# A change to a kernel

A Trainium2 kernel in raw Bass. Each change is traced through the code before it is run; then its result is given, and at the end why.

## The inputs

From the reference program:

~~~python
D_MODEL = 2048
BATCH = 1
SEQ = 256
DEPTH = 1
SSM_WIDTH = D_MODEL // 2
SSM_GROUP = 16
SSM_GROUPS = SSM_WIDTH // SSM_GROUP
SSM_STATE = 64
DT_MIN = 0.001
DT_MAX = 0.1
ATTN_HEADS = 8
HEAD_DIM = 128
ATTN_WIDTH = ATTN_HEADS * HEAD_DIM
MOBA_BLOCK = 256
MOBA_TOPK = 3
Q_BLOCK = 128
REL_BUCKETS = 32
REL_MAX_DIST = 128
D_FF = 4 * D_MODEL
N_MOD = 6
EPS = 1e-6
NEG_INF = -1e30
IN_WIDTH = SSM_WIDTH + 3 * ATTN_WIDTH + 2 * D_MODEL
NSA_WIDTH = D_MODEL // 2
NSA_HEADS = NSA_WIDTH // HEAD_DIM
NSA_KV_HEADS = max(1, NSA_HEADS // 4)
NSA_GROUP = NSA_HEADS // NSA_KV_HEADS
CMP_LEN = 32
CMP_STRIDE = 16
SLC_LEN = 64
N_SELECT = 16
FORCED_SCORE = 1e4
WINDOW = 512
WIN_BLOCK = 128
SLC_Q_CHUNK = 32
RNN_WIDTH = D_MODEL - NSA_WIDTH
RNN_BLOCKS = RNN_WIDTH // HEAD_DIM
RNN_BLOCK_DIM = RNN_WIDTH // RNN_BLOCKS
CONV_WIDTH = 4
LRU_C = 8.0
PEER_HEADS = 8
PEER_KEYS = 128
PEER_EXPERTS = PEER_KEYS * PEER_KEYS
PEER_TOPK = 16
PEER_DQ = 256
PEER_TOK_CHUNK = 128
ROPE_THETA = 10000.0
def setup_inputs(seed=0):
    out = dict(first_inputs(seed))
    for name, value in second_inputs(seed + 1).items():
        if name != "x":
            out[name + "_2"] = value
    return out
def setup_inputs(seed=0):
    import zlib
    import numpy as np
    out = dict(_drawn_inputs(seed))
    spreads = {}
    factors = {'rel_bias': 3.039,
     'norm_mix_g': 8.0,
     'ssm_a_re': 64.0,
     'ssm_a_im': 64.0,
     'ssm_log_dt': 64.0,
     'ssm_b_re': 64.0,
     'ssm_b_im': 64.0,
     'ssm_c_re': 64.0,
     'ssm_c_im': 64.0,
     'b_glu': 8.0,
     'norm_mlp_g': 5.101,
     'norm_mix_g_2': 6.627,
     'norm_ffn_g_2': 28.847,
     'q_norm_g_2': 8.0,
     'k_norm_g_2': 8.0,
     'cmp_pe_k_2': 185.983,
     'cmp_pe_v_2': 90.723,
     'gate_b_2': 6.156,
     'conv_b_2': 5.11,
     'lru_ba_2': 8.0,
     'lru_bi_2': 5.716,
     'out_g_attn_2': 58.659,
     'out_g_rnn_2': 67.644}
    for name, (base, spread) in spreads.items():
        noise = np.random.default_rng([zlib.crc32(name.encode()), seed]).standard_normal(out[name].shape)
        drawn = base * np.exp(spread * noise) if base else spread * noise
        out[name] = jnp.asarray(drawn.astype(out[name].dtype))
    for name, factor in factors.items():
        out[name] = (out[name] * factor).astype(out[name].dtype)
    return out
~~~

## The kernel

This version passes the check below. Parts that the changes do not touch are left out, as marked.

~~~python
from contextlib import ExitStack
import numpy as np
import concourse.bass as bass
from concourse import mybir
F32 = mybir.dt.float32
F32R = mybir.dt.float32r
I32 = mybir.dt.int32
U32 = mybir.dt.uint32
ALU = mybir.AluOpType
ACT = mybir.ActivationFunctionType
AX = mybir.AxisListType
P = 128
T = 256
D = 2048
DC = D // P
EPS = 1e-6
# ... lines 17 to 19 left out
    at = 0
# ... lines 21 to 33 left out
RAW, HI, AHEAD = 6, 4, 3
PAN = {}
def _panels():
    at = 0
# ... lines 38 to 42 left out
        PAN[name] = at
# ... lines 44 to 48 left out
def _heads():
    at = PAN["qkv"]
    for h in range(8):
# ... lines 52 to 56 left out
        if h == 0:
            first = at
# ... lines 59 to 64 left out
def _second():
    at = PAN["xr"]
    for first, n in ((0, 16), (34, 8), (32, 1), (66, 2), (33, 1), (68, 16), (58, 8), (42, 16), (16, 16)):
# ... lines 68 to 74 stand in the diff
class Chain:
    def __init__(self, engine, semaphore):
        self.engine, self.semaphore, self.n = engine, semaphore, 0
    def __call__(self, instruction, wait=True):
# ... lines 79 to 82 left out
    def wait(self):
        self.engine.wait_ge(self.semaphore, self.n)
GRP = {}
FREED = []
def _groups():
    at, count = 0, {"a": 0, "d": 0, "f": 0}
# ... lines 89 to 94 left out
        GRP[name] = at
# ... lines 96 to 99 left out
_groups()
def head_group(h):
    return GRP["head0"] if h == 0 else GRP["heads"] + 3 * (h - 1)
# ... lines 103 to 108 stand in the diff
def in2_panel(n):
    for name, first, count in (("xg", 29, 8), ("ksw", 21, 8), ("gl", 20, 1), ("q", 13, 7), ("q0", 12, 1), ("kv", 8, 4)):
        if n >= first:
            return PAN[name] + 2 * (n - first)
# ... lines 113 to 117 left out
N2 = 32
PICKS = 128
# ... lines 120 to 143 left out
    before = [r for r in range(q) if PLACES[r] == PLACES[q]]
    return STEPS[before[-1]][:2] if before else None
PARTS = ((0, 0, 2), (0, 2, 5), (0, 5, 8), (1, 0, 2), (1, 2, 4), (1, 4, 6), (1, 6, 8))
# ... lines 147 to 167 left out
    at = 0
# ... lines 169 to 171 left out
    return at
CONSTS = _consts()
SEMS = """
# ... lines 175 to 181 stand in the diff
"""
def constants():
    out = np.zeros((P, CONSTS), np.float32)
    def put(name, value):
        at, n = CON[name]
# ... lines 187 to 201 left out
    add, mul = np.zeros((P, 2, 16), np.float32), np.zeros((P, 2, 16), np.float32)
# ... lines 203 to 221 left out
def build(nc, a):
    ctx = ExitStack()
    with ctx:
        def sb(name, shape, dt=F32):
            return ctx.enter_context(nc.sbuf_tensor(name, shape, dt))
# ... lines 227 to 229 left out
        ones = sb("ones", [P, P])
        mod = sb("mod", [P, 12 * DC])
        gain = sb("gain", [P, DC])
        rstd = sb("rstd", [P, 2, T])
        csil = sb("csil", [P, 2, DC])
        sg = sb("sg", [P, 4, T])
        mix = sb("mix", [P, 2, T])
        stat = sb("stat", [P, 5, 32])
        sp4 = sb("sp4", [P, 8])
        gate_t = sb("gate_t", [P, 2, 24])
        kcn = sb("kcn", [P, 32])
        kcn2 = sb("kcn2", [P, 32])
        kcr = sb("kcr", [P, 2, 32])
        vcx = sb("vcx", [P, 32])
        cs = sb("cs", [P, 3, 16])
        with ExitStack() as over:
            raws_r = over.enter_context(nc.sbuf_tensor("raws_r", [P, RAW, 8, P], F32R))
        w_lo = [raws_r[:, i, :, :] for i in range(RAW)]
# ... lines 248 to 255 left out
        w_hi = [sb(f"w_hi{i}", [P, 8, P], F32R) for i in range(HI)]
        opa_both = sb("opa_both", [P, DC, 2, T], F32R)
        opa_hi, opa_lo = opa_both[:, :, 0, :], opa_both[:, :, 1, :]
        acts = sb("acts", [P, 32, T])
        tmp = acts[:, 16:32, :]
        with ExitStack() as early:
            def es(name, shape, dt=F32):
                return early.enter_context(nc.sbuf_tensor(name, shape, dt))
# ... lines 264 to 268 left out
        idx_t = sb("idx_t", [P, 2 * PICKS], I32)
        with ExitStack() as over_b:
            wide_b = over_b.enter_context(nc.sbuf_tensor("wide_b", [P, 4, D], F32))
        opb_both = sb("opb_both", [P, DC, 2, T], F32R)
        opb_hi, opb_lo = opb_both[:, :, 0, :], opb_both[:, :, 1, :]
        def flat(ap):
            return ap.rearrange("p a t -> p (a t)")
# ... lines 276 to 278 left out
        c_x = flat(acts[:, 24:32, :]).rearrange("p (r g m) -> p r g m", r=2, g=32)
        ssm_flat = ssm_w[:, :, :, :, :].rearrange("p a b c t -> p (a b c t)")
        b_x = ssm_flat[:, 0:2048].rearrange("p (r g m) -> p r g m", r=2, g=32)
# ... lines 282 to 288 stand in the diff
        ab_tmp = a_raws[:, 2:4, :].rearrange("p r (g m) -> p r g m", g=32)
        ca_x = a_acc[:, 0:2, :].rearrange("p r (g m) -> p r g m", g=32)
        ab_t = a_acc[:, 2:4, :].rearrange("p r (j s) -> p r j s", j=8)
# ... lines 292 to 297 left out
        acc16 = a_acc[:, :, :].rearrange("p h (c t) -> p (h c) t", t=T)
        raw16 = a_raws[:, :, :].rearrange("p h (c t) -> p (h c) t", t=T)
        u_buf, r_buf = raw16[:, 0:8, :], raw16[:, 8:16, :]
        i_buf, q_buf = acts[:, 20:28, :], acc16[:, 5:13, :]
        def square_of(i):
# ... lines 303 to 313 stand in the diff
        score = flat(acts[:, 16:32, :]).rearrange("p (u k) -> p u k", u=32)
        p_acc = [flat(acts[:, 16 + 8 * c:24 + 8 * c, :]) for c in range(2)]
        top_v = flat(raw16[:, 0:2, :]).rearrange("p (u k) -> p u k", u=32)
        top_i = flat(raw16[:, 2:4, :]).rearrange("p (u k) -> p u k", u=32)
        top_u = top_i.bitcast(U32)
        top_f = flat(raw16[:, 4:6, :]).rearrange("p (u k) -> p u k", u=32)
# ... lines 320 to 328 left out
        ps = ctx.enter_context(nc.psum_tensor("ps", [P, 8, 512], F32))
        S = {n: ctx.enter_context(nc.semaphore("s_" + n)) for n in SEMS.split()}
# ... lines 331 to 333 left out
        def col(name, j=0, n=1):
            at = COL[name][0] + j
            return cols[:, at:at + n]
# ... lines 337 to 339 left out
        ident = cst("ident")
# ... lines 341 to 344 left out
        UNITS = 16
        mean2, rs2 = [mix[:, :, :], sg[:, 0:2, :]], [rstd[:, :, :], sg[:, 2:4, :]]
        def modcol(v, n=DC, j=0):
            return mod[:, v * DC + j:v * DC + j + n]
        def wait_freed(engine, group):
            name, count = FREED[group]
            engine.wait_ge(S[name], count)
# ... lines 352 to 413 left out
        def _(pe):
            def mm(out, lhs, rhs, start, stop):
                return nc.tensor.matmul(out, lhs, rhs, start=start, stop=stop)
# ... lines 417 to 441 left out
            def linear(p0, g0, rhs, groups=16, ready=None, beat=None, swapped=False, sums=None, between=None,
                       both=None):
                def half(j, x):
                    if both is not None:
                        wide_panel(halves(p0, j, swapped)[x], j % 4, both, 8 * x, x == 0, x == 1,
                                   ready if j == 0 else None)
                        return
                    panel(halves(p0, j, swapped)[x], ps[:, j % 4, 0:T], rhs, 8 * x, x == 0, x == 1,
                          ready if j == 0 else None)
                for j in range(groups):
                    if g0 + j >= 4:
                        wait_freed(pe, g0 + j - 4)
                    half(j, 0)
                    if not (swapped and j < 4):
                        half(j, 1)
                    elif j == 3:
                        for i in range(4):
                            half(i, 1)
                    if between:
                        between(j)
                    if beat is not None and (beat + j) % BEATS == 0:
                        ada_sums(2 + (beat + j) // BEATS)
                    if sums and (j >= 5 if swapped else j >= 2):
                        for k in range(4) if swapped and j == 5 else (j - 2,):
                            sums(k)
                if sums:
                    sums(groups - 2)
                    sums(groups - 1).then_inc(S["ss"], 1)
            def plain_sums(base):
                def add(k):
                    pe.wait_ge(S["sq"], base + k + 1)
                    return mm(ps[:, 6, 0:T], ones[:, :], tmp[:, k, :], k == 0, k == DC - 1)
                return add
# ... lines 475 to 556 left out
            def drive(j):
                if j:
                    pe.wait_ge(S["wdone"], j)
                for r in range(2):
                    for i in range(4):
                        rows = slice(32 * i, 32 * i + 32)
                        out = ps[:, 4 + i, r * N_CHUNK:(r + 1) * N_CHUNK]
                        mm(out, ab_t[rows, r, j, :], u_even[j][rows], True, False)
                        m = mm(out, b_t[rows, r, j, :], u_odd[j][rows], False, True)
                m.then_inc(S["vmm"], 1)
# ... lines 567 to 697 left out
            linear(PAN["out"], GRP["out"], opa, ready=("op", 16, 4), beat=0, swapped=True, sums=plain_sums(4),
                   both=opa_both)
            for q in range(4):
                linear(PAN["ff"] + 64 * q, GRP[f"ff1_{q}"], opa, ready=("op", 20, 2), beat=16 + 32 * q, swapped=q == 0,
                       both=opa_both)
# ... lines 703 to 706 left out
            def part(n, x):
# ... lines 708 to 713 left out
            def recurrent(r):
                p = PAN[f"lru{r}"]
                pe.wait_ge(S["lo"], p + 1)
                if r == 1:
                    pe.wait_ge(S["lsig"], 8)
# ... lines 719 to 724 left out
            def square_sums(i):
                pe.wait_ge(S["zsq"], i + 1)
                mm(ps[:, 4 + i % 2, :], ones[:, :], flat(square_of(i)), True, True).then_inc(S["zss"], 1)
            def swap_pair(k):
                pe.wait_ge(S["zy"], k + 1)
# ... lines 730 to 745 stand in the diff
            pe.wait_ge(S["uop"], 1)
            recurrent(0)
# ... lines 748 to 750 left out
            pe.wait_ge(S["lsig"], 16)
            mm(ps[:, 6, :], cst("swap"), flat(acts[:, 8:10, :]), True, True).then_inc(S["zsw"], 1)
# ... lines 753 to 766 left out
            pe.wait_ge(S["zmean"], 2)
            square_sums(3)
            pe.wait_ge(S["zrot"], 2)
            swap_pair(2)
            pe.wait_ge(S["blkd"], 1)
            pe.wait_ge(S["zmean"], 3)
            compress(0)
            pe.wait_ge(S["zrot"], 3)
            swap_pair(3)
# ... lines 776 to 791 stand in the diff
            for qc in range(2):
                m = nc.tensor.transpose(ps[:, 6, qc * P:(qc + 1) * P], acc16[:, 4, qc * P:(qc + 1) * P], ident)
# ... lines 794 to 800 left out
            pe.wait_ge(S["kcd"], 1)
            pe.wait_ge(S["vctc"], 1)
            pe.wait_ge(S["zrot"], 5)
# ... lines 804 to 832 left out
            def attend(n):
# ... lines 834 to 839 left out
                if 5 <= n < N2 + 5:
# ... lines 841 to 851 left out
                    m.then_inc(S["pv"], 1)
            for i in range(12):
                part(31 + i // 2, i % 2)
                if i == 0:
                    pe.wait_ge(S["ptct"], 4)
# ... lines 857 to 870 stand in the diff
                for b in range(4):
                    for k in range(4):
# ... lines 873 to 875 left out
            for x in range(2):
                p = PAN["keys"] + x
                pe.wait_ge(S["lo"], p + 1)
                for c in range(2):
                    for b in range(8):
# ... lines 881 to 885 left out
                        hi, lo = opb_hi[:, hp, c * P:(c + 1) * P], opb_lo[:, hp, c * P:(c + 1) * P]
# ... lines 887 to 909 left out
        def _(act):
            link = Chain(act, S["chain_a"])
            split_n = [0]
            def split_to(limit):
                for p in range(split_n[0], min(limit, PANELS)):
                    act.wait_ge(land[p % RAW], 16 * (BEFORE + p // RAW + 1))
                    if p >= HI:
                        act.wait_ge(S["panel"], p - HI + 1)
                    nc.scalar.activation(w_hi[p % HI][:, :, :].rearrange("p b n -> p (b n)"), raw[p % RAW],
                                         ACT.Copy).then_inc(S["hi"], 1)
                    split_n[0] = p + 1
# ... lines 921 to 928 left out
            def keep_up(p0, n, swapped=False, square=None):
                for j in range(n):
                    split_to(halves(p0, j, swapped)[1] + 1 + AHEAD)
                    if square and j:
                        square(j - 1)
                if square:
                    square(n - 1)
            def square_row(group):
                def put(k):
                    wait_freed(act, group + k)
                    nc.scalar.activation(tmp[:, k, :], x_res[:, k, :], ACT.Square).then_inc(S["sq"], 1)
                return put
            def square_twice(group):
                def put(k):
                    wait_freed(act, group + k)
                    nc.scalar.activation(tmp[:, k, :], x_res[:, k, :], ACT.Square).then_inc(S["sq"], 1)
                    nc.scalar.activation(acts[:, k, :], x_res[:, k, :], ACT.Square,
                                         scale=col("norm_final_g", k)).then_inc(S["sq"], 1)
                return put
            def inverse_root(out, x):
                link(nc.scalar.activation(out, x, ACT.Ln))
                return nc.scalar.activation(out, out, ACT.Exp, scale=-0.5)
# ... lines 951 to 957 left out
            def operand(n, shift):
                act.wait_ge(S["gn"], n + 1)
                for j in range(8):
                    act.wait_ge(S["nt"], 8 * n + j + 1)
                    for k in range(2 * j, 2 * j + 2):
                        link(nc.scalar.activation(tmp[:, k, :], tmp[:, k, :], ACT.Identity, bias=shift[:, k:k + 1],
                                                  scale=gain[:, k:k + 1]), wait=False)
                    link.wait()
                    s = slice(2 * j, 2 * j + 2)
                    nc.scalar.activation(opa_hi[:, s, :], tmp[:, s, :], ACT.Copy).then_inc(S["nh"], 1)
            def root(n, out, x):
# ... lines 969 to 988 stand in the diff
            act.wait_ge(S["ang"], 1)
            for k in range(2):
# ... lines 991 to 1102 left out
            def take_group(n):
                p = in2_panel(n)
                split_to(p + 2 + AHEAD)
                act.wait_ge(S["panel"], p + 2)
                place = IN2_PLACES[n] if n < 33 else None
                dst = acts[:, place, :] if place is not None else acc16[:, 4 if n == 20 else n - 33, :]
                A(dst, ps[:, in2_bank(n), 0:T], ACT.Copy).then_inc(S["freed_a"], 1)
# ... lines 1110 to 1150 left out
            take_group(20)
            wait_freed(act, GRP["in2"] + 20)
            A(acc16[:, 4, :], acc16[:, 4, :], ACT.Sigmoid, bias=col("gate_b_2")).then_inc(S["gsig"], 1)
# ... lines 1154 to 1165 stand in the diff
            pair_root(4)
            square(5)
            take_group(25)
            take_group(26)
            pair_root(5)
            take_group(27)
            act.wait_ge(S["cmx"], 1)
# ... lines 1173 to 1179 stand in the diff
                    ins = A(v_tok2[:, :, 2 * b + v, :], ps[:, 2 + 2 * b, 2 * v * P:2 * (v + 1) * P].rearrange(
                        "p (k d) -> p k d", k=2), ACT.Copy)
                ins.then_inc(S["vtc2"], 1)
            take_group(30)
            for b in range(4):
# ... lines 1185 to 1190 stand in the diff
                else:
# ... lines 1192 to 1211 stand in the diff
                done = halves(PAN["wq"], j, True)[1] + 1
                split_to(done + AHEAD)
                act.wait_ge(S["panel"], done)
                A(opb_hi[:, j, :], ps[:, j % 4, 0:T], ACT.Copy).then_inc(S["hid"], 1)
            split_to(PANELS)
            for b in range(8):
                act.wait_ge(S["hft"], b + 1)
                c = b // 4
                A(hf[c][:, (b % 4) * 512:(b % 4 + 1) * 512], ps[:, b, :], ACT.Copy).then_inc(S["hfc"], 1)
# ... lines 1221 to 1224 left out
            def soften(part):
                c, h0, h1 = PARTS[part]
# ... lines 1227 to 1231 left out
            for c in range(2):
# ... lines 1233 to 1235 left out
                for i, k in enumerate(BY_PE):
# ... lines 1237 to 1240 left out
                    A(mix[:, i % 2, 0:P], ident, ACT.Identity,
                      scale=dots_t[:, c * PICKS + k:c * PICKS + k + 1]).then_inc(S["diag"], 1)
# ... lines 1243 to 1329 left out
        def _(dve):
            link = Chain(dve, S["chain_v"])
            V = nc.vector
            TT, TS, STT = V.tensor_tensor, V.tensor_scalar, V.scalar_tensor_tensor
            rest_n = [0]
            def rest_to(limit):
                for p in range(rest_n[0], min(limit, PANELS)):
                    dve.wait_ge(S["hi"], p + 1)
                    TT(w_lo[p % RAW].rearrange("p b n -> p (b n)"), raw[p % RAW],
                       w_hi[p % HI][:, :, :].rearrange("p b n -> p (b n)").bitcast(F32),
                       ALU.subtract).then_inc(S["lo"], 1)
                    rest_n[0] = p + 1
# ... lines 1342 to 1405 left out
            def refine(r, mean):
                link(TT(mean, mean, r, ALU.mult))
                link(TT(mean, mean, r, ALU.mult))
                link(TS(mean, mean, -0.5, 1.5, ALU.mult, ALU.add))
                link(TT(r, r, mean, ALU.mult))
# ... lines 1411 to 1669 left out
            def add_gated(p0, gate, beat=None, swapped=False):
                for j in range(16):
                    done = halves(p0, j, swapped)[1] + 1
                    rest_to(done + AHEAD)
                    dve.wait_ge(S["panel"], done)
                    link(STT(x_res[:, j, :], ps[:, j % 4, 0:T], modcol(gate, 1, j), x_res[:, j, :], ALU.mult, ALU.add))
                    STT(x_res[:, j, :], ps[:, j % 4, T:2 * T], modcol(gate, 1, j), x_res[:, j, :], ALU.mult,
                        ALU.add).then_inc(S["freed_d"], 1)
                    if beat is not None:
                        on_beat(beat + j)
# ... lines 1680 to 1717 left out
            def conv(half):
# ... lines 1719 to 1730 left out
                ins = TT(opb_lo[:, d_, :], u_buf[:, s_, :], opb_hi[:, d_, :].bitcast(F32), ALU.subtract)
# ... lines 1732 to 1737 left out
            def rotate(c, bank, n, t):
                z = acts[:, c:c + 2, :]
                dve.wait_ge(S["zsw"], n + 1)
                link(TT(t, ps[:, bank, :].rearrange("p (a t) -> p a t", a=2), sinb, ALU.mult), wait=False)
                link(TT(z, z, cosb, ALU.mult))
                TT(z, z, t, ALU.add).then_inc(S["zrot"], 1)
            def turn_blocks(x, c0, pe_name):
                for g in range(2):
                    at = acts[:, c0 + g, :]
                    src = bass.AP(at.tensor, at.offset, [at.ap[0], [1, 32], [16, 15]])
                    dst = blk[x].rearrange("p (l m) -> p l m", m=30)[:, :, 15 * g:15 * g + 15]
# ... lines 1749 to 1756 stand in the diff
            def scale_pair(k):
                dve.wait_ge(S["zrs"], k + 1)
                refine(rs2[k % 2], mean2[k % 2])
                z = acts[:, PAIRS[k]:PAIRS[k] + 2, :]
                g = col("q_norm_g_2") if k < 4 else col("k_norm_g_2", k - 3)
                STT(z, z, g, rs2[k % 2], ALU.mult, ALU.mult).then_inc(S["zy"], 1)
            def turn_pair(k):
                if k >= 2:
# ... lines 1765 to 1789 stand in the diff
            conv(0)
            rest_to(kv + AHEAD)
            wait_freed(dve, GRP["in2"] + 7)
# ... lines 1793 to 1795 left out
            dve.wait_ge(S["zrot"], 1)
# ... lines 1797 to 1799 left out
            wait_freed(dve, GRP["in2"] + 11)
            turn_blocks(1, 14, "cmp_pe_v_2").then_inc(S["blkd"], 1)
# ... lines 1802 to 1841 stand in the diff
                S["kcd"], 1)
            dve.wait_ge(S["vctp"], 1)
            TS(vct[0:15], ps[0:15, 3, 0:2 * P].rearrange("p (g d) -> p g d", g=2), 1.0, None,
               ALU.mult).then_inc(S["vctc"], 1)
# ... lines 1846 to 1866 left out
            TT(pcx, pcx, cs[:, 0, :].unsqueeze(2).broadcast_to([P, 16, 15]), ALU.subtract).then_inc(S["cmx"], 1)
# ... lines 1868 to 1874 left out
            link(V.reciprocal(cs[:, 0, :], cs[:, 0, :]))
            dve.wait_ge(S["gtc"], 1)
            g0 = gate_t[:, :, :].rearrange("p c (h k) -> p h c k", k=3)[:, :, :, 0]
# ... lines 1878 to 1883 stand in the diff
            for i in range(12):
                rest_to(xg + 5 + i + AHEAD)
                for n in range(3 * i, 3 * i + 3):
# ... lines 1887 to 1915 stand in the diff
            for j in range(16):
                rest_to(halves(PAN["wq"], j, True)[1] + 1 + AHEAD)
                dve.wait_ge(S["hid"], 64 + j + 1)
                TT(opb_lo[:, j, :], ps[:, j % 4, 0:T], opb_hi[:, j, :].bitcast(F32), ALU.subtract).then_inc(
                    S["freed_d"], 1)
            def best16(units, src, values, indices):
                for r in range(2):
                    s8_ = slice(8 * r, 8 * r + 8)
                    for u in range(units):
                        link(V.max(values[:, u, s8_], src[:, u, :]), wait=False)
                    link.wait()
                    for u in range(units):
                        link(V.max_index(indices[:, u, s8_], values[:, u, s8_], src[:, u, :]), wait=False)
                    link.wait()
                    if r == 0:
                        for u in range(units):
                            link(V.match_replace(src[:, u, :], values[:, u, s8_], src[:, u, :], -3e38), wait=False)
# ... lines 1933 to 1951 stand in the diff
                    whole, part_f, out = dec[x][:, vs, :], dec[2 + x][:, vs, :], dec[4 + x][:, vs, :]
                    link(TS(whole.bitcast(I32), pick[:, vs, :].bitcast(I32), arg, None, op))
                    link(V.tensor_copy(part_f, whole.bitcast(I32)))
                    link(TT(hot, part_f.unsqueeze(3).broadcast_to(sh), iota.broadcast_to(sh), ALU.is_equal))
# ... lines 1956 to 1962 stand in the diff
                n, vs = h1 - h0, slice(8 * c + h0, 8 * c + h1)
                g3 = gsm_t.rearrange("p (u k) -> p u k", u=16)[:, vs, :]
                dve.wait_ge(S["gg"], part + 1)
# ... lines 1966 to 1972 left out
            def finish(c):
                for b in range(4):
                    dve.wait_ge(S["tout"], 4 * c + b + 1)
                    for k in range(4):
                        xs = x_res[:, 4 * b + k, c * P:(c + 1) * P]
                        ins = STT(xs, ps[:, 4 * c + b, k * P:(k + 1) * P], modcol(11, 1, 4 * b + k), xs, ALU.mult,
                                  ALU.add)
                        if k < 3:
                            link(ins, wait=False)
                        else:
                            link.wait()
                            ins.then_inc(S["xout"], 1)
            for c in range(2):
                for k in range(PICKS):
                    n, at = 2 * c * PICKS + k, c * PICKS + k
# ... lines 1988 to 1994 stand in the diff
                    V.tensor_tensor_reduce(gslot[n % SLOTS], gslot[n % SLOTS], hf[c], 1.0, 0.0, ALU.mult, ALU.add,
                                           dots_t[:, at:at + 1]).then_inc(S["used"], 1)
# ... lines 1997 to 2038 left out
    q, kc, vc, ks, vs, kw, vw, gl, xr, xg = np.split(
        w2, np.cumsum([1024, 256, 256, 256, 256, 256, 256, 24, 1024]), axis=1)
# ... lines 2041 to 2057 left out
        at, n = COL[name]
# ... lines 2059 to 2082 left out
def kernel(**inputs):
# ... lines 2084 to 2089 left out
    a["line"] = nc.dram_tensor("bias_line", (8, P * 3 * P), F32, kind="Internal").ap()
# ... lines 2091 to 2096 left out
~~~

## The check

Each version is built for the chip and then run in the instruction-level simulator with its race detector on. The run must end, and the outputs must be finite and agree with the reference within bounds. A version can fail by a data race, a semaphore race, a deadlock, NaN or inf, wrong values, a read of memory that it has not written, or a refusal by the build. The simulator fills memory that was never written with NaN and refuses most reads of bytes that still belong to an earlier tile. The race detector takes semaphore waits and drains, with what follows from them, as order. Queue order serves between TensorE's matmuls and transposes, except in the row-tile case below; on another engine it does not order a compute instruction's write after an earlier compute instruction's read, whatever the distance. It also counts as data races, when nothing orders them, two engines on one PSUM bank and 32-partition quadrant, reads included; two matmuls from different row tiles of one tiling mode into one bank and quadrant; and two Pool instructions in which different Q7 cores both read or both write the same 16 partitions, the cores being counted from each operand's start partition. A wait on an engine's compute instruction covers its earlier compute instructions. Most reads of SBUF or PSUM bytes last written under another tensor's name are refused, padding included.

## Change 1, to the kernel above

~~~diff
--- before.py
+++ after.py
@@ -68,7 +68,7 @@
         ORDER[at:at + n] = range(PAN["xr"] + first, PAN["xr"] + first + n)
         at += n
 _second()
-for _start in (PAN["u"], PAN["out"], PAN["ff"], PAN["xr"], PAN["wq"]):
+for _start in (PAN["u"], PAN["out"], PAN["ff"], PAN["xr"], PAN["out2"], PAN["wq"]):
     ORDER[_start:_start + 8] = [_start + i for i in (0, 2, 4, 6, 1, 3, 5, 7)]
 def halves(p0, j, swapped):
     return (p0 + j, p0 + 4 + j) if swapped and j < 4 else (p0 + 2 * j, p0 + 2 * j + 1)
@@ -103,6 +103,7 @@
 ADA_GROUPS, HALVES = 6, 4
 SC = float(P) ** -0.5
 TWO_PI = (6.28125, 0.0019350051879882812, 3.0199159819e-07)
+SQUARES = (8, 9, 14, 15, 16, 17, 18, 19)
 IN2_PLACES = (*range(20, 28), 8, 9, 14, 15, *range(8), None, 10, 11, 12, 13, 16, 17, 18, 19, 28, 29, 30, 31)
 def in2_bank(n):
     return n % 4 if n < 21 else n % 2
@@ -175,7 +176,7 @@
 small xload rload bload land0 land1 land2 land3 land4 land5 aland0 aland1 aland2 aland3 aland4 aland5 bland0 bland1 bland2 bland3 hi lo panel freed_a freed_d init sigc csl ada adan
 adaps adacol sq ss mean rs nt nh op chain_v chain_p chain_a par ang sin bf ab k0 k0c bt btc cs cx vmm wdone prod
 ymm yadd yg ghi glo gmul msig mterm hid fhalf fsum ffc line_ps line line_out bias vt vtc sc sm ex pn tp ptc pv ov
-uop gn zsq zss zmean zrs zy zsw zrot blkd lsig lsq lgel gsig scan rnn kcc ksq kss kmean krs kcd vcc vctp vctc
+uop gn zsq zss zmean zrs zy zsw zrot blkd lsig lsq lgel gsig rnn kcc ksq kss kmean krs kcd vcc vctp vctc
 vtt2 vtc2 gtt gtc csc cmx cex cpn cpt ptct ysq yss ymean yrs yy yhi yop hft hfc scc eix g1 gg used
 gat0 gat1 gat2 gat3 gat4 gat5 gat6 gat7
 gat8 gat9 gat10 gat11 gat12 gat13 used_p wgt gel diag padd tout xout store
@@ -282,7 +283,7 @@
         b_f = ssm_flat[:, 2048:4096].rearrange("p (r g m) -> p r g m", r=2, g=32)
         b_tmp = ssm_cs[:, :, :, :, :].rearrange("p a b c t -> p (a b c t)")[:, 0:2048].rearrange(
             "p (r g m) -> p r g m", r=2, g=32)
-        p_buf = acts[:, 24:28, :]
+        p_buf = wide_b[:, 2, 1024:2048].rearrange("p (u t) -> p u t", u=4)
         pt_buf = mix
         bias = [sg[:, h, :] if h < 2 else acts[:, 22 + h, :] for h in range(8)]
         ab_f = a_raws[:, 0:2, :].rearrange("p r (g m) -> p r g m", g=32)
@@ -303,11 +304,11 @@
             return acts[:, 28 + 2 * (i % 2):30 + 2 * (i % 2), :]
         blk = [flat(acts[:, i:i + 4, :])[:, 0:960] for i in (10, 16)]
         opb_flat = opb_both[:, :, :, :].rearrange("p k x t -> p (k x t)")
-        blk_hi = [opb_flat[:, 2048 * i:2048 * i + 960] for i in range(2)]
-        blk_lo = [opb_flat[:, 2048 * i + 1024:2048 * i + 1984] for i in range(2)]
+        blk_both = [opb_flat[:, 2048 * i:2048 * i + 1920].rearrange("p (l x m) -> p l x m", l=32, x=2) for i in range(2)]
         turn_of = [acc16[:, 2 * i:2 * i + 2, :] for i in range(2)]
-        v_tok2 = flat(acts[:, 20:24, :]).rearrange("p (k v d) -> p k v d", k=2, v=4)
-        pct = flat(acc16[:, 5:13, :]).rearrange("p (u q) -> p u q", u=16)
+        v_tok2 = wide_b[:, 2, 0:1024].rearrange("p (k v d) -> p k v d", k=2, v=4)
+        pct = wide_b[:, 3, :].rearrange("p (u q) -> p u q", u=16)
+        turned = [acc16[0:60, 15, i * P:(i + 1) * P] for i in range(2)]
         pc = acc16[:, 13, :].rearrange("p (u n) -> p u n", u=16)
         vct = acc16[:, 14, :].rearrange("p (g d) -> p g d", g=2)
         hf = [flat(acts[:, 8 * c:8 * c + 8, :]) for c in range(2)]
@@ -730,16 +731,14 @@
                 mm(ps[:, 6 + k % 2, :], cst("swap"), flat(acts[:, PAIRS[k]:PAIRS[k] + 2, :]), True, True).then_inc(
                     S["zsw"], 1)
             def compress(x):
+                out = ps[0:60, 4 + x, 0:P]
                 for j in range(4):
                     p = PAN["cmp"] + 4 * x + j
                     pe.wait_ge(S["lo"], p + 1)
                     for b in range(8):
-                        at = 30 * (8 * j + b)
-                        hi, lo = blk_hi[x][:, at:at + 30], blk_lo[x][:, at:at + 30]
-                        first, last = j + b == 0, j == 3 and b == 7
-                        mm(ps[:, 4 + x, 0:30], w_hi[p % 4][:, b, :], hi, first, False)
-                        mm(ps[:, 4 + x, 0:30], w_hi[p % 4][:, b, :], lo, False, False)
-                        m = mm(ps[:, 4 + x, 0:30], w_lo[p % RAW][:, b, :], hi, False, last)
+                        both = blk_both[x][:, 8 * j + b, :, :].rearrange("p x m -> p (x m)")
+                        mm(out, both, w_hi[p % 4][:, b, :], j + b == 0, False)
+                        m = mm(out, both, w_lo[p % RAW][:, b, :], False, j == 3 and b == 7)
                     m.then_inc(S["panel"], 1)
             for n in range(8, 12):
                 group(n)
@@ -776,16 +775,20 @@
             pe.wait_ge(S["zmean"], 4)
             compress(1)
             group(21)
-            pe.wait_ge(S["ksq"], 1)
+            pe.wait_ge(S["kcc"], 1)
             wait_freed(pe, GRP["in2"] + 20)
-            mm(ps[:, 2, 0:30], ones[:, :], kcn2[:, 0:30], True, True).then_inc(S["kss"], 1)
+            mm(ps[:, 2, 0:30], turned[0], ident[0:60, 0:30], True, False)
+            mm(ps[:, 2, 0:30], turned[0], ident[0:60, 30:60], False, True).then_inc(S["kss"], 1)
             group(22)
             pe.wait_ge(S["vcc"], 1)
             for g in range(2):
-                m = nc.tensor.transpose(ps[0:15, 3, g * P:(g + 1) * P], vcx[:, 15 * g:15 * g + 15], ident)
+                out = ps[0:15, 3, g * P:(g + 1) * P]
+                mm(out, ident[0:60, 15 * g:15 * g + 15], turned[1], True, False)
+                m = mm(out, ident[0:60, 30 + 15 * g:45 + 15 * g], turned[1], False, True)
             m.then_inc(S["vctp"], 1)
+            pe.wait_ge(S["ksq"], 1)
+            mm(ps[:, 2, 0:30], ones[:, :], kcn2[:, 0:30], True, True).then_inc(S["kss"], 1)
             group(23)
-            pe.wait_ge(S["kcc"], 1)
             square_sums(4)
             pe.wait_ge(S["gsig"], 1)
             pe.wait_ge(S["zrot"], 4)
@@ -857,14 +860,20 @@
                     pe.wait_ge(S["vtc2"], 2)
                 for n in range(3 * i, 3 * i + 3):
                     attend(n)
+            def attended_sums(k):
+                pe.wait_ge(S["ysq"], k + 1)
+                return mm(ps[:, 4, 0:T], ones[:, :], acts[:, SQUARES[k], :], k == 0, k == 7)
+            pe.wait_ge(S["sm"], UNITS + 32)
+            for k in range(7):
+                attended_sums(k)
             attend(36)
-            for x in range(2):
-                pe.wait_ge(S["ysq"], x + 1)
-                src = i_buf if x == 0 else r_buf
-                for k in range(8):
-                    m = mm(ps[:, 2, x * T:(x + 1) * T], ones[:, :], src[:, k, :], k == 0, k == 7)
-                m.then_inc(S["yss"], 1)
-            linear(PAN["out2"], GRP["out2"], opb, ready=("yop", 0, 8), sums=plain_sums(52), both=opb_both)
+            attended_sums(7).then_inc(S["yss"], 1)
+            pe.wait_ge(S["ysq"], 9)
+            for k in range(8):
+                m = mm(ps[:, 5, 0:T], ones[:, :], r_buf[:, k, :], k == 0, k == 7)
+            m.then_inc(S["yss"], 1)
+            linear(PAN["out2"], GRP["out2"], opb, ready=("yop", 0, 2), swapped=True, sums=plain_sums(52),
+                   both=opb_both)
             linear(PAN["wq"], GRP["wq"], opa, ready=("op", 36, 2), swapped=True)
             wait_freed(pe, GRP["wq"] + 15)
             for c in range(2):
@@ -969,20 +978,20 @@
                 act.wait_ge(S["mean"], n)
                 nc.scalar.activation(out, x, ACT.Sqrt).then_inc(S["rs"], 1)
             def attend(n):
+                if 4 <= n < N2 + 4:
+                    u = n - 4
+                    nk = P * (u // 2 % 2 + 1)
+                    act.wait_ge(S["tp"], UNITS + u + 1)
+                    if u >= 2:
+                        act.wait_ge(S["pv"], UNITS + u - 1)
+                    nc.scalar.activation(pt_buf[:, u % 2, 0:nk], ps[:, 6 + u % 2, 0:nk], ACT.Copy).then_inc(
+                        S["ptc"], 1)
                 if n < N2:
                     nk = P * (n // 2 % 2 + 1)
                     act.wait_ge(S["sm"], UNITS + n + 1)
                     nc.scalar.activation(p_buf[:, n % 4, 0:nk], p_buf[:, n % 4, 0:nk], ACT.Exp,
                                          bias=stat[:, 0, n:n + 1], scale=-1.0,
                                          accum_out=stat[:, 2, n:n + 1]).then_inc(S["ex"], 1)
-                if 2 <= n < N2 + 2:
-                    u = n - 2
-                    nk = P * (u // 2 % 2 + 1)
-                    act.wait_ge(S["tp"], UNITS + u + 1)
-                    if u >= 2:
-                        act.wait_ge(S["pv"], UNITS + u - 1)
-                    nc.scalar.activation(pt_buf[:, u % 2, 0:nk], ps[:, 6 + u % 2, 0:nk], ACT.Copy).then_inc(
-                        S["ptc"], 1)
             act.wait_ge(S["small"], 32)
             for b, name in enumerate(("c", "c_2")):
                 nc.scalar.activation(csil[:, b, :], col(name, 0, DC), ACT.Sigmoid).then_inc(S["sigc"], 1)
@@ -1154,12 +1163,13 @@
             split_to(PAN["cmp"] + 4)
             pair_root(3)
             split_to(PAN["ksw"])
-            act.wait_ge(S["kcc"], 1)
+            split_to(PAN["ksw"] + 2 + AHEAD)
+            act.wait_ge(S["kcc"], 2)
             A(kcn2[:, 0:30], kcn[:, 0:30], ACT.Square).then_inc(S["ksq"], 1)
             take_group(21)
+            take_group(22)
             act.wait_ge(S["kmean"], 1)
             inverse_root(kcr[:, 1, 0:30], kcr[:, 0, 0:30]).then_inc(S["krs"], 1)
-            take_group(22)
             square(4)
             take_group(23)
             take_group(24)
@@ -1173,7 +1183,6 @@
             A(pc[:, :, 0:15], pc[:, :, 0:15], ACT.Exp, scale=SC).then_inc(S["cex"], 1)
             take_group(28)
             take_group(29)
-            act.wait_ge(S["scan"], 1)
             for b in range(2):
                 act.wait_ge(S["vtt2"], b + 1)
                 for v in range(2):
@@ -1185,6 +1194,9 @@
                 act.wait_ge(S["cpt"], b + 1)
                 A(pct[0:15, 4 * b:4 * b + 4, :], ps[0:15, (5, 3, 6, 7)[b], :].rearrange("p (u q) -> p u q", u=4),
                   ACT.Copy).then_inc(S["ptct"], 1)
+            def square_head(h):
+                act.wait_ge(S["ov"], UNITS + 2 * h + 2)
+                A(acts[:, SQUARES[h], :], acts[:, h, :], ACT.Square).then_inc(S["ysq"], 1)
             for i in range(12):
                 if i % 2:
                     take_group(31 + i // 2)
@@ -1192,20 +1204,33 @@
                     split_to(in2_panel(31 + i // 2) + 1 + AHEAD)
                 for n in range(3 * i, 3 * i + 3):
                     attend(n)
+                    if n >= 10 and n % 4 == 2:
+                        square_head((n - 10) // 4)
+                if i == 10:
+                    wait_freed(act, GRP["in2"] + 32)
+                    A(acts[:, 28:32, :], acts[:, 28:32, :], ACT.Gelu).then_inc(S["lgel"], 1)
             wait_freed(act, GRP["in2"] + 36)
-            A(acts[:, 28:32, :], acts[:, 28:32, :], ACT.Gelu).then_inc(S["lgel"], 1)
             A(acc16[:, 0:4, :], acc16[:, 0:4, :], ACT.Gelu).then_inc(S["lgel"], 1)
+            square_head(7)
+            link(A(stat[:, 4, 0:1], stat[:, 0, 0:1], ACT.Sqrt, scale=0.0), wait=False)
             split_to(PAN["out2"] + AHEAD)
-            act.wait_ge(S["ov"], UNITS + 16)
-            A(i_buf, acts[:, 0:8, :], ACT.Square).then_inc(S["ysq"], 1)
+            def y_root(x):
+                act.wait_ge(S["ymean"], x + 1)
+                A(rstd[:, x, :], mix[:, x, :], ACT.Sqrt).then_inc(S["yrs"], 1)
+            def y_high(i):
+                act.wait_ge(S["yy"], i + 1)
+                s = slice(2 * i, 2 * i + 2)
+                A(opb_hi[:, s, :], acts[:, s, :] if i < 4 else u_buf[:, 2 * i - 8:2 * i - 6, :], ACT.Copy).then_inc(
+                    S["yhi"], 1)
+            y_root(0)
             act.wait_ge(S["rnn"], 1)
             A(r_buf, u_buf, ACT.Square).then_inc(S["ysq"], 1)
-            act.wait_ge(S["ymean"], 1)
-            inverse_root(rs2[0], mean2[0]).then_inc(S["yrs"], 1)
-            for x in range(2):
-                act.wait_ge(S["yy"], x + 1)
-                A(opb_hi[:, 8 * x:8 * x + 8, :], acts[:, 0:8, :] if x == 0 else u_buf, ACT.Copy).then_inc(S["yhi"], 1)
-            keep_up(PAN["out2"], 16, False, square_row(GRP["out2"]))
+            for i in range(2):
+                y_high(i)
+            y_root(1)
+            for i in range(2, 8):
+                y_high(i)
+            keep_up(PAN["out2"], 16, True, square_row(GRP["out2"]))
             root(5, rstd[:, 1, :], rstd[:, 0, :])
             operand(3, modcol(9))
             for j in range(16):
@@ -1749,8 +1774,10 @@
                     link(TT(dst, src, col(pe_name, 0, 32).unsqueeze(2).broadcast_to([P, 32, 15]), ALU.add),
                          wait=False)
                 link.wait()
-                link(TS(blk_hi[x], blk[x], 1.0, None, ALU.mult))
-                return TT(blk_lo[x], blk[x], blk_hi[x].bitcast(F32), ALU.subtract)
+                whole = blk[x].rearrange("p (l m) -> p l m", m=30)
+                hi, lo = blk_both[x][:, :, 0, :], blk_both[x][:, :, 1, :]
+                link(TS(hi, whole, 1.0, None, ALU.mult))
+                return TT(lo, whole, hi.bitcast(F32), ALU.subtract)
             def mean_of(i):
                 dve.wait_ge(S["zss"], i + 1)
                 TS(flat(mean2[i % 2]), ps[:, 4 + i % 2, :], 1.0 / P, EPS, ALU.mult, ALU.add).then_inc(S["zmean"], 1)
@@ -1765,25 +1792,24 @@
                     dve.wait_ge(S["zrot"], k)
                 rotate(PAIRS[k], 6 + k % 2, k + 1, turn_of[k % 2])
             halves8 = [slice(4 * i, 4 * i + 4) for i in range(2)]
-            def decay(x):
-                r = r_buf[:, halves8[x], :]
-                link(TS(r, r, 1.0, None, ALU.add))
-                for k in range(4):
-                    link(V.reciprocal(r_buf[:, 4 * x + k, :], r_buf[:, 4 * x + k, :]), wait=False)
-                link.wait()
+            def decay(k):
+                if k == 0:
+                    dve.wait_ge(S["lsq"], 1)
+                    link(TS(r_buf, r_buf, 1.0, None, ALU.add))
+                link(V.reciprocal(r_buf[:, k, :], r_buf[:, k, :]), wait=False)
             def drive(x):
                 r, q, i, u = (b[:, halves8[x], :] for b in (r_buf, q_buf, i_buf, u_buf))
+                link.wait()
                 link(TT(i, i, u, ALU.mult), wait=False)
                 link(TT(q, q, r, ALU.mult))
+            def join(x):
+                r, q, i = (b[:, halves8[x], :] for b in (r_buf, q_buf, i_buf))
                 link(STT(q, q, 2.0, i, ALU.mult, ALU.mult), wait=False)
                 link(TS(r, r, 2.0, -1.0, ALU.mult, ALU.add))
             def scan(x):
                 for k in range(4 * x, 4 * x + 4):
-                    ins = V.tensor_tensor_scan(u_buf[:, k, :], r_buf[:, k, :], q_buf[:, k, :], 0.0, ALU.mult, ALU.add)
-                    if k < 7:
-                        link(ins, wait=False)
-                    else:
-                        ins.then_inc(S["scan"], 1)
+                    link(V.tensor_tensor_scan(u_buf[:, k, :], r_buf[:, k, :], q_buf[:, k, :], 0.0, ALU.mult, ALU.add),
+                         wait=False)
             xr, kv, q, gl, cmp, ksw, xg = (PAN[name] for name in ("xr", "kv", "q", "gl", "cmp", "ksw", "xg"))
             rest_to(xr + 9 + AHEAD)
             wait_freed(dve, GRP["in2"] + 3)
@@ -1802,40 +1828,35 @@
             dve.wait_ge(S["blkd"], 1)
             rest_to(q + 6 + AHEAD)
             scale_pair(0)
-            dve.wait_ge(S["lsq"], 1)
-            decay(0)
             rest_to(q + 8 + AHEAD)
             mean_of(1)
             turn_pair(0)
-            dve.wait_ge(S["lsig"], 16)
-            drive(0)
             rest_to(q + 10 + AHEAD)
             scale_pair(1)
-            decay(1)
             rest_to(q + 12 + AHEAD)
             mean_of(2)
             turn_pair(1)
-            drive(1)
             rest_to(q + 14 + AHEAD)
             scale_pair(2)
-            scan(0)
             rest_to(gl + 2 + AHEAD)
             mean_of(3)
             turn_pair(2)
             rest_to(cmp + 2 + AHEAD)
             scale_pair(3)
-            scan(1)
             rest_to(cmp + 4 + AHEAD)
             turn_pair(3)
             dve.wait_ge(S["panel"], cmp + 4)
-            TS(kcn[:, 0:30], ps[:, 4, 0:30], 1.0, None, ALU.mult).then_inc(S["kcc"], 1)
+            TS(turned[0], ps[0:60, 4, 0:P], 1.0, None, ALU.mult).then_inc(S["kcc"], 1)
             rest_to(cmp + 8 + AHEAD)
             dve.wait_ge(S["panel"], cmp + 8)
-            TS(vcx[:, 0:30], ps[:, 5, 0:30], 1.0, None, ALU.mult).then_inc(S["vcc"], 1)
+            TS(turned[1], ps[0:60, 5, 0:P], 1.0, None, ALU.mult).then_inc(S["vcc"], 1)
             rest_to(ksw + 2 + AHEAD)
             dve.wait_ge(S["kss"], 1)
+            TS(kcn[:, 0:30], ps[:, 2, 0:30], 1.0, None, ALU.mult).then_inc(S["kcc"], 1)
+            rest_to(ksw + 4 + AHEAD)
+            dve.wait_ge(S["kss"], 2)
             TS(kcr[:, 0, 0:30], ps[:, 2, 0:30], 1.0 / P, EPS, ALU.mult, ALU.add).then_inc(S["kmean"], 1)
-            rest_to(ksw + 4 + AHEAD)
+            rest_to(ksw + 5 + AHEAD)
             dve.wait_ge(S["krs"], 1)
             refine(kcr[:, 1, 0:30], kcr[:, 0, 0:30])
             STT(kcn[:, 0:30], kcn[:, 0:30], col("k_norm_g_2", 0), kcr[:, 1, 0:30], ALU.mult, ALU.mult).then_inc(
@@ -1878,6 +1899,11 @@
             link(TT(cs[:, 2, :].rearrange("p (h c) -> p h c", c=2), cs[:, 0, :].rearrange("p (h c) -> p h c", c=2),
                     g0, ALU.mult))
             TT(pcx, pcx, cs[:, 2, :].unsqueeze(2).broadcast_to([P, 16, 15]), ALU.mult).then_inc(S["cpn"], 1)
+            rest_to(xg + 2 + AHEAD)
+            decay(0)
+            decay(1)
+            rest_to(xg + 4 + AHEAD)
+            decay(2)
             def unit_gate(n):
                 at = 3 * (n // 4) + 1 + n % 2
                 return gate_t[:, n // 2 % 2, at:at + 1]
@@ -1887,29 +1913,70 @@
                     attend(n, unit_gate)
                     if n >= 7 and n % 2:
                         take_out((n - 7) // 2)
+                if i == 0:
+                    decay(3)
+                elif i == 1:
+                    dve.wait_ge(S["lsig"], 16)
+                    drive(0)
+                elif i == 2:
+                    join(0)
+                elif 3 <= i < 7:
+                    decay(i + 1)
+                elif i == 7:
+                    drive(1)
+                elif i == 8:
+                    join(1)
+                elif i < 11:
+                    scan(i - 9)
+                else:
+                    link.wait()
+                    dve.wait_ge(S["lgel"], 1)
+                    link(TT(u_buf[:, 0:4, :], u_buf[:, 0:4, :], acts[:, 28:32, :], ALU.mult), wait=False)
             take_out(15)
             dve.wait_ge(S["lgel"], 2)
-            link(TT(u_buf[:, 0:4, :], u_buf[:, 0:4, :], acts[:, 28:32, :], ALU.mult), wait=False)
-            TT(u_buf[:, 4:8, :], u_buf[:, 4:8, :], acc16[:, 0:4, :], ALU.mult).then_inc(S["rnn"], 1)
-            dve.wait_ge(S["yss"], 2)
-            TS(flat(mean2[0]), ps[:, 2, :], 1.0 / 1024, EPS, ALU.mult, ALU.add).then_inc(S["ymean"], 1)
-            dve.wait_ge(S["yrs"], 1)
-            refine(rs2[0], mean2[0])
-            outs = (acts[:, 0:8, :], u_buf)
-            for x in range(2):
-                for k in range(8):
-                    ins = STT(outs[x][:, k, :], outs[x][:, k, :], col("out_g_2", 8 * x + k), rs2[0][:, x, :],
-                              ALU.mult, ALU.mult)
-                    if k < 7:
+            link(TT(u_buf[:, 4:8, :], u_buf[:, 4:8, :], acc16[:, 0:4, :], ALU.mult))
+            link.wait()
+            V.tensor_copy(stat[:, 4, 1:2], stat[:, 0, 0:1]).then_inc(S["rnn"], 1)
+            def y_mean(x):
+                dve.wait_ge(S["yss"], x + 1)
+                TS(mix[:, x, :], ps[:, 4 + x, 0:T], 1.0 / 1024, EPS, ALU.mult, ALU.add).then_inc(S["ymean"], 1)
+            def y_root(x):
+                dve.wait_ge(S["yrs"], x + 1)
+                link(V.reciprocal(rstd[:, x, :], rstd[:, x, :]))
+                refine(rstd[:, x, :], mix[:, x, :])
+            def y_scale(i):
+                for k in range(2 * i, 2 * i + 2):
+                    y = acts[:, k, :] if k < 8 else u_buf[:, k - 8, :]
+                    ins = STT(y, y, col("out_g_2", k), rstd[:, i // 4, :], ALU.mult, ALU.mult)
+                    if k % 2 == 0:
                         link(ins, wait=False)
                     else:
                         link.wait()
                         ins.then_inc(S["yy"], 1)
-            for x in range(2):
-                dve.wait_ge(S["yhi"], x + 1)
-                TT(opb_lo[:, 8 * x:8 * x + 8, :], outs[x], opb_hi[:, 8 * x:8 * x + 8, :].bitcast(F32),
-                   ALU.subtract).then_inc(S["yop"], 1)
-            add_gated(PAN["out2"], 8)
+            def y_low(i):
+                dve.wait_ge(S["yhi"], i + 1)
+                s = slice(2 * i, 2 * i + 2)
+                TT(opb_lo[:, s, :], acts[:, s, :] if i < 4 else u_buf[:, 2 * i - 8:2 * i - 6, :],
+                   opb_hi[:, s, :].bitcast(F32), ALU.subtract).then_inc(S["yop"], 1)
+            y_mean(0)
+            y_root(0)
+            y_scale(0)
+            y_scale(1)
+            y_low(0)
+            y_mean(1)
+            y_scale(2)
+            y_low(1)
+            y_scale(3)
+            y_low(2)
+            y_root(1)
+            y_low(3)
+            for i in range(4, 8):
+                y_scale(i)
+                if i > 4:
+                    y_low(i - 1)
+                rest_to(PAN["out2"] + AHEAD + i - 3)
+            y_low(7)
+            add_gated(PAN["out2"], 8, None, True)
             norm_gain("norm_ffn_g_2", modcol(10)).then_inc(S["gn"], 1)
             row_root(5, 4)
             operand(3, rstd[:, 1, :])
@@ -1933,19 +2000,31 @@
                         link.wait()
             iota = cst("iota16").unsqueeze(1).unsqueeze(1)
             def choose(part):
+                rank_keys(part)
+                rank_pairs(part)
+                name_rows(part)
+            def spans(part):
                 c, h0, h1 = PARTS[part]
-                n, us, vs = h1 - h0, slice(16 * c + 2 * h0, 16 * c + 2 * h1), slice(8 * c + h0, 8 * c + h1)
-                sh = [P, n, 16, 16]
+                return c, h0, h1 - h0, slice(16 * c + 2 * h0, 16 * c + 2 * h1), slice(8 * c + h0, 8 * c + h1)
+            def rank_keys(part):
+                c, h0, n, us, vs = spans(part)
                 best16(2 * n, score[:, us, :], top_v[:, us, :], top_u[:, us, :])
                 link(V.tensor_copy(top_f[:, us, :], top_u[:, us, :]), wait=False)
+                link.wait()
+            def rank_pairs(part):
+                c, h0, n, us, vs = spans(part)
+                sh = [P, n, 16, 16]
                 tv = top_v[:, us, :].rearrange("p (u h) k -> p u h k", h=2)
-                tf = top_f[:, us, :].rearrange("p (u h) k -> p u h k", h=2)
                 c4 = cand[:, 0:n, :].rearrange("p u (a b) -> p u a b", a=16)
                 link(TT(c4, tv[:, :, 0, :].unsqueeze(3).broadcast_to(sh),
                         tv[:, :, 1, :].unsqueeze(2).broadcast_to(sh), ALU.add))
                 best16(n, cand[:, 0:n, :], val[:, vs, :], pick[:, vs, :].bitcast(U32))
                 g3 = gsm_t.rearrange("p (u k) -> p u k", u=16)[:, vs, :]
                 TT(g3, val[:, vs, :], val[:, vs, 0:1].broadcast_to([P, n, 16]), ALU.subtract).then_inc(S["g1"], 1)
+            def name_rows(part):
+                c, h0, n, us, vs = spans(part)
+                sh = [P, n, 16, 16]
+                tf = top_f[:, us, :].rearrange("p (u h) k -> p u h k", h=2)
                 at = 2048 * c + 256 * h0
                 hot = flat(acts[:, 16:32, :])[:, at:at + 256 * n].rearrange("p (u k a) -> p u k a", u=n, k=16)
                 for x, (op, arg) in enumerate(((ALU.logical_shift_right, 4), (ALU.bitwise_and, 15))):
@@ -1956,7 +2035,7 @@
                     link(TT(hot, hot, tf[:, :, x, :].unsqueeze(2).broadcast_to(sh), ALU.mult))
                     link(V.tensor_reduce(out, hot, AX.X, ALU.add))
                 link(STT(dec[6][:, vs, :], dec[4][:, vs, :], 128.0, dec[5][:, vs, :], ALU.mult, ALU.add))
-                V.tensor_copy(idx_t[:, 128 * c + 16 * h0:128 * c + 16 * h1].rearrange("p (u k) -> p u k", k=16),
+                V.tensor_copy(idx_t[:, 128 * c + 16 * h0:128 * c + 16 * (h0 + n)].rearrange("p (u k) -> p u k", k=16),
                               dec[6][:, vs, :]).then_inc(S["eix"], 1)
             def normalise(part):
                 c, h0, h1 = PARTS[part]
@@ -1988,7 +2067,12 @@
                     if c == 1 and k == 16:
                         finish(0)
                     if c == 0 and k == 8:
-                        choose(2)
+                        rank_keys(2)
+                    if c == 0 and k == 20:
+                        rank_pairs(2)
+                    if c == 0 and k == 32:
+                        name_rows(2)
+                    if c == 0 and k == 44:
                         for part in range(3):
                             normalise(part)
                     dve.wait_ge(S[f"gat{n % SLOTS}"], 16 * (n // SLOTS + 1))
~~~

### Trace

1. Hunks in order.
 - `ORDER`: the `out2` panels join the swapped order.
 - `SQUARES` (acts 8, 9, 14-19) is added; semaphore `scan` goes.
 - `p_buf`, `v_tok2` and `pct` move to `wide_b` rows 2 and 3; `blk_both` interleaves hi and lo in `opb_flat`; `turned` takes acc16 slot 15, partitions 0-59.
 - PE `compress`: the blocks become the stationary operand, with a 60-partition output in banks 4 and 5.
 - PE: `turned` goes through `ident` into bank 2 (`kss` 1), transposed, and into bank 3 (`vctp`), its rows picked; the norm sum is `kss` 2.
 - PE: `attended_sums` in bank 4, r_buf sums in bank 5; `out2` is swapped with `ready=("yop", 0, 2)`.
 - ACT `attend`: the `ptc` copy lags by 4 and comes before Exp.
 - ACT: `kcc` wait becomes 2, `take_group(22)` moves earlier, the `scan` wait goes.
 - ACT: `square_head`, an earlier Gelu, `y_root`, `y_high`, a swapped `keep_up`.
 - DVE: `turn_blocks` writes `blk_both`; decay, drive, join and scan move to just before and into the attention loop; the `kcc`/`kss` steps double.
 - DVE: the y section becomes eight chunks with `rest_to` calls inside; `choose` is split in three.

2. Storage. `wide_b` is 4 x 2048 = 8192 words, and `opb_both` is 16 x 2 x 256 = 8192. Rows 2 and 3 are then opb k 8 to 15, if the two coincide as the `over_b` stack suggests. `blk_both` ends at 2048 + 1920 = 3968, below row 2 at 4096. In the printed lines `p_buf`, `v_tok2` and `pct` are written under the `wide_b` name, and y_high writes k 8-15 only for i >= 4, after yss 2. No clash shows.

3. `compress`. `both` is [128, 60] and w is [128, 128], giving out [60, 128]: legal for TensorE. `mm(ps[:, 2, 0:30], turned[0], ident[0:60, 0:30], True, False)` and its second half add rows 0-29 and 30-59. The V version picks rows 15g and 30+15g, which are hi and lo of the same blocks. The values agree.

4. Can the K norm chain stall? DVE posts kcc 1 and vcc 1. After group 21 PE posts kss 1; DVE copies `kcn` and posts kcc 2. ACT, having split to ksw+5, squares and posts ksq. PE passes group 22 and vcc, and posts kss 2. DVE's `rest_to(ksw + 4 + AHEAD)` needs hi ksw+7, which `take_group(22)` supplies through its split_to(ksw+7) once group 22's first half is in; that half needs no later DVE step. Then kmean and krs follow. `rest_to(ksw + 5 + AHEAD)` needs hi ksw+8, from `take_group(23)`, which ACT reaches after posting krs and running square(4). Square's body is left out; the printed lines show no cycle here.

5. Attention lag. ACT does ptc u = n-4, from n=4 (u=0) through n=35 (u=31); PE uses u = n-5, so n=5 finds ptc of u=0 and n=36 finds u=31. `square_head` runs at n = 10, 14, ..., 34 for h = 0..6 and needs `take_out(2h+1)`, which DVE runs at n = 4h+9, one step earlier. The last case is h=6: ov UNITS+14, take_out(13) at n=33, ACT at n=34. It does not depend on attend(36), so PE's ysq 7 wait before attend(36) is met.

6. Do the squares overwrite live keys? square(5) precedes take_group(25), so the second key pair would be groups 23 and 24 in places 12 and 13, and acts 16-19 would hold V, transposed before `vtc2`. `PAIRS` is left out, as are the score and PV banks in PE `attend`; bank 4 is entered only after sm UNITS+32. Nothing printed contradicts either.

7. The new DVE tail, with panel counts. Its loop is
 `for i in range(4, 8): y_scale(i)`, then y_low(i-1) if i > 4, then `rest_to(PAN["out2"] + AHEAD + i - 3)`.
 At i=4 the limit is out2+4, so p = out2+3 is handled with `dve.wait_ge(S["hi"], p + 1)`, that is hi >= out2+4.

8. How far has ACT split by then? `take_group(36)` has p = xg+14 and calls split_to(xg+19). Panels are consumed in order and xg has 16, so out2 is at least xg+16; if equal, this is out2+3. `split_to(PAN["out2"] + AHEAD)` also ends at out2+3, last panel out2+2. So hi stands at out2+3.

9. Does ACT split panel out2+3 before it needs DVE again? After that call ACT runs y_root(0), the rnn square, y_high(0), y_high(1), y_root(1), then `for i in range(2, 8): y_high(i)`, and only then `keep_up(PAN["out2"], 16, True, ...)`. Neither y_root nor y_high calls split_to. `S["hi"]` is raised in split_to alone among the printed lines.

10. Follow the values. DVE y_scale(0..3) give yy 4, and y_scale(4) at i=4 gives yy 5. ACT's y_high(4) passes with yy >= 5. y_high(5) waits for yy >= 6. That comes from y_scale(5) at i=5, behind DVE's wait for hi >= out2+4. DVE waits for ACT's split, and ACT for DVE's scaling. PE cannot break the ring: in its first half-panels `out2` finds lo up to out2+3 and then waits, and neither hi nor yy is raised by PE. The old code had no rest_to between its yy steps, so ACT reached keep_up freely.

11. Could the split's own panel wait matter? p = out2+3 would ask panel >= out2, which the end of xg meets; ACT is simply not at that instruction. Engine streams run in program order, so no schedule avoids the ring.

12. Remaining places, briefly. `rank_keys`, `rank_pairs` and `name_rows` keep the old arithmetic, with h1 replaced by h0 + n, the same number. The stat[:, 4] dummies use separate columns 0 and 1.

13. Weighing. Steps 2 to 6 leave only unseen lines. Steps 7 to 10 give a wait cycle between the Scalar and Vector engines that is certain on every schedule and comes before any output exists. The run is forecast to hang at ACT's yy 6 wait and DVE's hi out2+4 wait.

Verdict before the run: it deadlocks (chance of passing: 4 in 100).

### Result

The version deadlocked.

~~~text
DeadlockException: Deadlock detected!
simulate(): machine quiescent with 43 timeline(s) still parked — deadlock:
  core 0 I-1291: parked on SemWait { wait: SyncWait { sync_type: semaphore, id: 122, ant_name: Some("s_panel"), wait_mode: sem_ge_imm, wait_value: Some(544), wait_reg: None }, receive_overhead_ns: 0 }
  core 0 I-14610: parked on SemWait { wait: SyncWait { sync_type: semaphore, id: 121, ant_name: Some("s_lo"), wait_mode: sem_ge_imm, wait_value: Some(544), wait_reg: None }, receive_overhead_ns: 29 }
~~~

## Trying a fix

Step 10 found this ring. The first line's 544 belongs to `s_panel`, the second's to `s_lo`. With `out2` starting at 540, the latter is likely PE's wait for panel 543, which DVE's `rest_to` cannot serve while `hi` stays at 543. ACT must split inside the `y_high` loop.

~~~diff
--- before.py
+++ after.py
@@ -1231,4 +1231,5 @@
             for i in range(2, 8):
                 y_high(i)
+                split_to(PAN["out2"] + AHEAD + i - 3)
             keep_up(PAN["out2"], 16, True, square_row(GRP["out2"]))
             root(5, rstd[:, 1, :], rstd[:, 0, :])
~~~

After `y_high(4)` ACT splits to out2+4, exactly what DVE awaits before `y_scale(5)`; the limits then match through out2+7. At i 2 and 3 the call does nothing. The last splits wait for panel counts up to out2+3, which PE reaches with `yop` 4 and three low panels, all supplied earlier. Storage is unchanged. The main risk is a race or wrong value in the later `out2` or expert stages, which the hang hid. Chance of passing: 85 in 100.

The patched version passed the check.

The run confirms the cure in the simulator; the patched version was not run on a chip. All four early `rest_to` calls stay. The price is that `y_high(6)` and `y_high(7)` now follow splits that wait for the first one and two `out2` panels. "ACT must split inside the `y_high` loop" is too strong: DVE's calls could also move behind `y_low(7)`, since ACT then has every `yy` that it needs to pass `y_high(7)` and reach `keep_up`. The reading of `s_lo` 544, and the 540 given for the start of `out2`, rest on left-out lines.

## Why change 1 failed

The rule comes from the code: `rest_to` waits for `S["hi"]` at p + 1, and among the printed lines only `split_to` on ACT raises `hi`. A `rest_to` between two handshakes therefore needs a matching split that ACT reaches without the later handshake. Before the change the y section of DVE had no `rest_to` at all.

A chip would hang too: an unsatisfiable set of semaphore waits is the first kernel-level cause in the Trainium skill's "Debugging Trainium Hangs".

The trace in hindsight. The forecast was right, by the real cause. Steps 7 to 10 decided it, and their numbers hold: DVE's first limit is one panel past ACT's last split. Step 11's count holds as well, since HI is 4.

The ACT and DVE waits of step 13 are not in the part of the message shown. They follow from the printed lines, and the patched version, which adds only a split on ACT between those waits, bears them out.

Steps 4 and 6 rested on left-out lines: the body of `square`, `PAIRS`, and the banks in PE `attend`. The patched version leaves those places alone and passes, which settles them for the simulator. No second fault showed.

To carry over. When prefetch steps are put between handshakes of two engines, count how far the partner engine has produced at that point of its own program, and, where the wait needs more than that, check that the missing production does not lie behind a handshake that the waiting engine still owes.
